# A change to a kernel

A Trainium2 kernel in Tile for eight cores. Each change is traced through the code before it is run; then its result is given, and at the end why.

## The inputs

From the reference program:

~~~python
D_MODEL = 1024
BATCH = 1
SEQ = 1024
DEPTH = 1
HEAD_DIM = 64
N_HEADS_DIL = 8
N_HEADS_SB = 8
D_DIL = N_HEADS_DIL * HEAD_DIM
D_SB = N_HEADS_SB * HEAD_DIM
D_MIX = D_DIL + D_SB
DILATION_PATTERNS = ((128, 1), (512, 4), (2048, 16))
SB_BLOCK = 128
N_GROUPS = 4
EXPERTS_PER_GROUP = 8
N_EXPERTS = N_GROUPS * EXPERTS_PER_GROUP
TOP_K = 2
D_FF_EXPERT = D_MODEL // 2
MOE_BLOCK = 128
NORM_EPS = 1e-6
kernel_name = "hymba_dilated_stickbreak_hmoe_block"
_drawn_inputs = setup_float32
def setup_float32(seed: int = 0) -> dict:
    key = jax.random.key(0)
    ks = jax.random.split(key, 16)
    d = D_MODEL
    def nrm(k, shape, std):
        return jax.random.normal(k, shape, jnp.float32) * std
    return {
        "x": nrm(ks[0], (BATCH, SEQ, d), 1.0),
        "c": nrm(ks[1], (BATCH, d), 1.0),
        "w_ada": nrm(ks[2], (DEPTH, d, 6 * d), 0.5 * d ** -0.5),
        "b_ada": nrm(ks[3], (DEPTH, 6 * d), 0.02),
        "g_mix": 1.0 + nrm(ks[4], (DEPTH, d), 0.02),
        "w_in": nrm(ks[5], (DEPTH, d, 3 * D_MIX), d ** -0.5),
        "g_dil_out": 1.0 + nrm(ks[6], (DEPTH, D_DIL), 0.02),
        "g_sb_out": 1.0 + nrm(ks[7], (DEPTH, D_SB), 0.02),
        "w_out": nrm(ks[8], (DEPTH, D_MIX, d), D_MIX ** -0.5),
        "g_ffn": 1.0 + nrm(ks[9], (DEPTH, d), 0.02),
        "w_group": nrm(ks[10], (DEPTH, d, N_GROUPS), d ** -0.5),
        "w_expert": nrm(ks[11], (DEPTH, d, N_EXPERTS), d ** -0.5),
        "w_gate": nrm(ks[12], (DEPTH, N_EXPERTS, d, D_FF_EXPERT), d ** -0.5),
        "w_up": nrm(ks[13], (DEPTH, N_EXPERTS, d, D_FF_EXPERT), d ** -0.5),
        "w_down": nrm(ks[14], (DEPTH, N_EXPERTS, D_FF_EXPERT, d), D_FF_EXPERT ** -0.5),
        "g_final": 1.0 + nrm(ks[15], (d,), 0.02),
    }
def setup_float32(seed=0):
    import zlib
    import numpy as np
    out = dict(_drawn_inputs(seed))
    spreads = {}
    factors = {'g_mix': 6.093, 'g_dil_out': 8.0, 'g_sb_out': 8.0, 'g_ffn': 6.319, 'g_final': 2.863}
    for name, (base, spread) in spreads.items():
        noise = np.random.default_rng([zlib.crc32(name.encode()), seed]).standard_normal(out[name].shape)
        drawn = base * np.exp(spread * noise) if base else spread * noise
        out[name] = __import__('jax').numpy.asarray(drawn.astype(out[name].dtype))
    for name, factor in factors.items():
        out[name] = (out[name] * factor).astype(out[name].dtype)
    return out
def setup_inputs():
    return {k: jnp.asarray(v).astype(jnp.bfloat16) for k, v in setup_float32(0).items()}
~~~

## The kernel

This version passes the check below. Parts that the changes do not touch are left out, as marked.

~~~python
import math
import ml_dtypes
import numpy as np
import concourse.bass as bass
from concourse import mybir
DT = mybir.dt
F32, F32R, BF16, FP16, I32 = DT.float32, DT.float32r, DT.bfloat16, DT.float16, DT.int32
ACTF = mybir.ActivationFunctionType
ALU = mybir.AluOpType
AX = mybir.AxisListType
GROUPS = [list(range(8))]
EPS = 1e-6
# ... lines 13 to 22 left out
def _log_scale():
    best = None
    for k in range(1024, 2048):
# ... lines 26 to 28 left out
        if best is None or err < best[0]:
            best = (err, a, b2, b3)
    return best[1:]
def _tables():
    a, b2, b3 = _log_scale()
    i = np.arange(128)
    dist = (7 - np.arange(8))[None, :, None] * 128 + i[:, None, None] - i[None, None, :]
    count = ((dist >= 0) & (dist <= 128)).astype(int)
    count += (dist >= 0) & (dist <= 512) & (dist % 4 == 0)
    count += (dist >= 0) & (dist % 16 == 0)
    far = np.float16(-30000.0)
    mask = np.select([count == 0, count == 1, count == 2], [far, np.float16(0), b2], b3).astype(np.float16)
    mask = mask.reshape(128, 1024)
    sbmask = np.where(i[None, :] >= i[:, None], far, np.float16(0)).astype(np.float16)
    ident = np.eye(128)
    ident_a = (ident * float(a)).astype(np.float16)
    upper = (i[:, None] < i[None, :]).astype(ml_dtypes.bfloat16)
    slots = np.broadcast_to(np.where(i < CAP, i, -9)[None, :], (128, 128)).astype(ml_dtypes.bfloat16)
    parts = [mask, sbmask, ident_a, upper, slots]
# ... lines 48 to 54 stand in the diff
    for r in range(8):
        for e in range(4):
            sel[r, 4 * r + e, e] = 1
    tok = np.ones((128, 8, 4, 3), np.float32)
    tok[..., 0] = i[:, None, None]
    tok[..., 1] = np.arange(8)[None, :, None]
    return c16.view(ml_dtypes.bfloat16), c32, alibi.astype(ml_dtypes.bfloat16), sel, tok.astype(ml_dtypes.bfloat16), ident.astype(ml_dtypes.bfloat16)
def kernel(tc, ins, outs):
    nc = tc.nc
    c16_np, c32_np, alibi_np, sel_np, tok_np, id_np = _tables()
    c16_d = nc.inline_tensor(c16_np)
    c32_d = nc.inline_tensor(c32_np)
    alibi_d = nc.inline_tensor(alibi_np)
# ... lines 68 to 70 left out
    pid = nc.sync.partition_id()
    h_dram = nc.dram_tensor("h_all", [1024, 1024], BF16)
    y_dram = nc.dram_tensor("y_all", [1152, 1024], BF16)
    with tc.sbuf_pool(name="keep", bufs=1) as kp, tc.psum_pool(name="pz", bufs=2) as pz, tc.psum_pool(name="ps", bufs=1) as ps:
        def wide(name="wide"):
            return pz.tile([128, 1024], F32, name=name, tag="wide")
        def bank(name, tag="acc", dt=F32):
            return ps.tile([128, 2048 // (4 if dt in (F32, F32R) else 2)], dt, name=name, tag=tag, bufs=2 if tag == "tp" else 1)
        def rsqrt(y, ms, t):
            nc.vector.tensor_scalar(t.bitcast(I32), ms.bitcast(I32), 1, None, op0=ALU.logical_shift_right)
            nc.vector.tensor_scalar(y.bitcast(I32), t.bitcast(I32), -1.0, 1597463007.0, op0=ALU.mult, op1=ALU.add)
            for _ in range(3):
                nc.vector.tensor_mul(t, y, y)
                nc.vector.scalar_tensor_tensor(t, t, -0.5, ms, op0=ALU.mult, op1=ALU.mult)
                nc.vector.scalar_tensor_tensor(y, t, 1.5, y, op0=ALU.add, op1=ALU.mult)
        def inv_rms(pool, name, ss, n, width):
            ms = pool.tile([128, width], F32, name=name + "_ms")
            t = pool.tile([128, width], F32, name=name + "_t")
            y = pool.tile([128, width], F32, name=name)
# ... lines 90 to 97 stand in the diff
            nc.sync.dma_start(out=wu[:], in_=ins["w_up"][0, e].rearrange("(t p) f -> p t f", p=128))
            nc.sync.dma_start(out=wd[:], in_=ins["w_down"][0, e].rearrange("(t p) f -> p t f", p=128))
# ... lines 100 to 106 stand in the diff
        upper = c16[:, 1280:1408]
# ... lines 108 to 113 stand in the diff
        nc.vector.memset(ones16[:], 1.0)
        ident_r = kp.tile([128, 128], F32R, name="ident_r")
        ones_r = kp.tile([64, 2], F32R, name="ones_r")
        nc.vector.tensor_copy(ones_r[:], ones32[0:64, 0:2])
        modT = kp.tile([128, 48], F32, name="modT")
        vT = kp.tile([128, 40], F32, name="vT")
        s_ffn = kp.tile([128, 8], F32, name="s_ffn")
        gate_mix = kp.tile([128, 1024], F32, name="gate_mix")
        gate_ffn = kp.tile([128, 1024], BF16, name="gate_ffn")
        x_own = kp.tile([128, 1024], BF16, name="x_own")
        xs1 = kp.tile([128, 1024], F32, name="xs1")
        w_out = kp.tile([128, 8, 1024], BF16, name="w_out")
        wr = kp.tile([128, 8, 36], BF16, name="wr")
        sel = kp.tile([32, 4], F32, name="sel")
        tok = kp.tile([128, 8, 4, 3], BF16, name="tok")
        gfin = kp.tile([128, 1024], BF16, name="gfin")
        wrs = kp.tile([128, 8, 36], F32, name="wrs")
        lb = kp.tile([128, 36], F32, name="lb")
        wta = kp.tile([32, 8, 128], F32, name="wta")
        qk = tc.alloc_tile_pool(name="qkv", bufs=1)
        o_mine = {"s": qk.tile([64, 8, 128], F32, name="o_s", tag="o")}
        qa = {h: qk.tile([128, 1024], BF16, name=f"qa_{h}", tag=f"qa_{h}") for h in "sd"}
        ka = {h: qk.tile([128, 1024], BF16, name=f"ka_{h}", tag=f"ka_{h}") for h in "sd"}
        kb = {h: qk.tile([128, 1024], BF16, name=f"kb_{h}", tag=f"kb_{h}") for h in "sd"}
        qb = {"s": qa["s"], "d": qk.tile([128, 1024], BF16, name="qb_d")}
        vs = qk.tile([128, 8, 128], F32R, name="vs", tag="vs")
        vd = qk.tile([128, 8, 128], F32R, name="vd")
# ... lines 141 to 148 stand in the diff
            wa_src = ins["w_ada"][0].rearrange("(t p) f -> p t f", p=128)
            row = lambda name, p: ins[name][0, :].rearrange("(t p) -> t p", p=p)
            xs = s0.tile([128, 8, 1024], BF16, name="xs")
            x_src = ins["x"][0].rearrange("(t p) d -> p t d", p=128)
            b6 = s0.tile([6, 128], BF16, name="b6")
            nc.sync.dma_start(out=v4[0:8, :], in_=row("c", 128))
            nc.scalar.dma_start(out=ident[:], in_=id_d[:, :])
            nc.sync.dma_start(out=wa[:, 0:4, :], in_=wa_src[:, 0:4, :])
# ... lines 157 to 165 stand in the diff
            nc.gpsimd.memset(qb["d"][64:128, :], 0.0)
            nc.gpsimd.memset(kb["d"][64:128, :], 0.0)
            nc.gpsimd.memset(qb["d"][64:96, :], 1.0)
            nc.sync.dma_start(out=c16[:], in_=c16_d[:, :])
            nc.sync.dma_start(out=v4[16:24, :], in_=row("g_ffn", 128))
# ... lines 171 to 176 stand in the diff
            ce = s0.tile([128, 8], F32, name="ce")
            nc.scalar.activation(ce[:], vT[:, 0:8], ACTF.Sigmoid)
            nc.vector.tensor_mul(ce[:], ce[:], vT[:, 0:8])
            chl = s0.tile([128, 8, 2], BF16, name="chl")
            nc.vector.tensor_copy(chl[:, :, 0], ce[:])
            nc.vector.tensor_sub(chl[:, :, 1], ce[:], chl[:, :, 0])
            mps = bank("mps")
# ... lines 184 to 186 left out
            mine = s0.tile([128, 6], F32, name="mine")
            mview = mps[:, 0:12].rearrange("p (b k) -> p b k", k=2)
            msum = s0.tile([128, 6], F32, name="msum")
            nc.vector.tensor_copy(msum[:], mview[:, :, 0])
            nc.vector.tensor_add(mine[:], mview[:, :, 1], msum[:])
            m6 = bank("m6", "op")
            nc.tensor.transpose(m6[0:6, 0:128], mine[:], ident32)
            mrow = s0.tile([6, 128], F32, name="mrow")
            nc.vector.tensor_add(mrow[:], m6[0:6, 0:128], b6[:])
            mall = s0.tile([6, 8, 128], F32, name="mall")
            with tc.collective(replica_groups=GROUPS, shared_outs=[mall[:]], sems=1) as cc:
# ... lines 198 to 204 stand in the diff
            nc.sync.dma_start(out=wr[:, :, 4:36], in_=ins["w_expert"][0].rearrange("(t p) g -> p t g", p=128))
            experts = [load_expert(kp, 0), load_expert(kp, 1)]
            nc.sync.dma_start(out=sel[:], in_=sel_d[bass.ds(pid, 1), :, :].rearrange("o r k -> (o r) k"))
            nc.sync.dma_start(out=tok[:], in_=tok_d[:, :, :, :])
            nc.sync.dma_start(out=gfin[:], in_=ins["g_final"][:].unsqueeze(0).to_broadcast([128, 1024]))
            mtp = bank("mtp", "op")
# ... lines 211 to 245 stand in the diff
            wl = s1.tile([128, 8, 384], BF16, name="wl")
            wflat = w[:].rearrange("p t j e -> p t (j e)")
# ... lines 248 to 277 stand in the diff
            b = bqk[:, g : g + 1]
            nc.scalar.activation(qa[h][lo, sl], f[lo, :], ACTF.Identity, bias=b[lo])
            nc.scalar.activation(ka[h][hi, sl], f[hi, :], ACTF.Identity, bias=b[hi])
            nc.vector.scalar_tensor_tensor(qa[h][hi, sl], f[lo, :], b[lo], qa[h][lo, sl], op0=ALU.add, op1=ALU.subtract)
# ... lines 282 to 310 stand in the diff
            n = 128 * (i + 1)
            z = wide("z")
            q = slice(128 * i, 128 * i + 128)
            for a in range(0, n, 512):
                b = min(a + 512, n)
                last = b == n
                nc.tensor.matmul(z[:, a:b], qa[head][:, q], ka[head][:, a:b], start=True, stop=False)
                nc.tensor.matmul(z[:, a:b], qb[head][:, q], kb[head][:, a:b], start=False, stop=head == "s" and not last)
                if head == "d":
                    m0 = 128 * (7 - i)
                    nc.tensor.matmul(z[:, a:b], ident_a, mask[:, m0 + a : m0 + b], start=False, stop=True)
                elif last:
                    nc.tensor.matmul(z[:, n - 128 : n], ident_a, sbmask, start=False, stop=True)
            state["z", head, i] = z
        def weights(head, i):
            n = 128 * (i + 1)
            z = state.pop(("z", head, i))
            wt = at.tile([128, 1024], F32R, name="wt", tag="wt", bufs=3)
            if head == "d":
                nm = at.tile([128, 1], F32, name="nm", tag="nm", bufs=4)
                nc.vector.tensor_reduce(nm[:], z[:, 0:n], AX.X, ALU.max, negate=True)
                nc.scalar.activation(wt[:, 0:n], z[:, 0:n], ACTF.Exp, bias=nm[:], accum_out=den[:, i : i + 1])
                nc.vector.reciprocal(den[:, i : i + 1], den[:, i : i + 1])
# ... lines 334 to 357 stand in the diff
            op = state["op", head]
            c = 128 * (i - i0)
            for j in range(i + 1):
                nc.tensor.matmul(op[:, c : c + 128], vv[head][:, j, :], pT[:, j, :], start=j == 0, stop=j == i)
            if i != grp[-1]:
                return
# ... lines 364 to 377 stand in the diff
                (recv,) = cc.sems
                inc = cc.remote_dma_broadcast_einops(dst, src, remote_sem=recv, rearrange="R p S f -> S p R f")
                cc.wait_inc(recv, inc, acquire=[dst])
        def mix_operands(oa, sq, og, oh, ol, g0):
            nc.scalar.activation(sq[:], oa[:], ACTF.Square)
            gain = lambda o: vT[0:64, g0 + o : g0 + 8 : 2].unsqueeze(2).to_broadcast([64, 4, 128])
            nc.vector.tensor_mul(og[0:64], oa[:, 0:8:2, :], gain(0))
            nc.vector.tensor_mul(og[64:128], oa[:, 1:8:2, :], gain(1))
            nc.scalar.copy(oh[:], og[:])
            nc.vector.tensor_sub(ol[:], og[:], oh[:])
        def mix_scale(name, pool, sq, tag):
            sp = bank("sp", tag)
            for r in range(8):
                nc.tensor.matmul(sp[:, 0:2], sq[:, r, :], ones_r[:], start=r == 0, stop=r == 7)
            return inv_rms(pool, name, sp[:, 0:1], 512, 1)
        def project_out(dst, oh, ol, j0, sl):
            for k, oo in enumerate((oh, ol)):
                for j in range(4):
                    nc.tensor.matmul(dst, oo[:, j, :], w_out[:, j0 + j, sl], start=k == 0 and j == 0, stop=k == 1 and j == 3)
# ... lines 397 to 415 left out
        def after_s():
            oa_s = qk.tile([64, 8, 128], F32, name="oa_s", tag="vs")
            exchange(oa_s[:], o_mine["s"][:])
            state["oa_s"] = oa_s
        def stickbreak_half():
            sq_s = at.tile([64, 8, 128], F32R, name="sq_s", tag="kpt", bufs=2)
            og_s = qk.tile([128, 4, 128], F32, name="og_s", tag="qa_s")
            oh_s = qk.tile([128, 4, 128], BF16, name="oh_s", tag="ka_s")
            ol_s = qk.tile([128, 4, 128], BF16, name="ol_s", tag="kb_s")
            mix_operands(state["oa_s"], sq_s, og_s, oh_s, ol_s, 32)
            rs_s = mix_scale("rs_s", at, sq_s, "acc")
            for hf in range(2):
                sl = slice(512 * hf, 512 * hf + 512)
                ys_p = bank("ys_p")
                project_out(ys_p[:], oh_s, ol_s, 4, sl)
                nc.vector.scalar_tensor_tensor(xs1[:, sl], ys_p[:], rs_s[:], gate_mix[:, sl], op0=ALU.mult, op1=ALU.mult)
                nc.vector.tensor_add(xs1[:, sl], xs1[:, sl], x_own[:, sl])
# ... lines 433 to 470 stand in the diff
        og_d = mo.tile([128, 4, 128], F32, name="og_d")
        oh_d = mo.tile([128, 4, 128], BF16, name="oh_d")
        ol_d = mo.tile([128, 4, 128], BF16, name="ol_d")
        mix_operands(oa_d, sq_d, og_d, oh_d, ol_d, 24)
        x1 = xs1
        xt = mo.tile([128, 512], F32, name="xt", bufs=2)
        ss2 = mo.tile([128, 2], F32, name="ss2")
        junk2 = mo.tile([128, 512], F32, name="junk2", bufs=2)
        x1T = mo.tile([128, 8, 128], F32, name="x1T")
        yp1 = wide("yp1")
        for hf in range(2):
            sl = slice(512 * hf, 512 * hf + 512)
            project_out(yp1[:, sl], oh_d, ol_d, 0, sl)
            if hf == 0:
                rs_d = mix_scale("rs_d", mo, sq_d, "op")
            nc.vector.scalar_tensor_tensor(xt[:], yp1[:, sl], rs_d[:], gate_mix[:, sl], op0=ALU.mult, op1=ALU.mult)
            nc.vector.tensor_add(x1[:, sl], xt[:], xs1[:, sl])
            nc.scalar.activation(junk2[:], x1[:, sl], ACTF.Square, accum_out=ss2[:, hf : hf + 1])
            tp = bank("tp", "tp")
            for k in range(4):
                nc.tensor.transpose(tp[:, 128 * k : 128 * k + 128], x1[:, 512 * hf + 128 * k : 512 * hf + 128 * k + 128], ident32)
            nc.scalar.copy(x1T[:, 4 * hf : 4 * hf + 4, :], tp[:].rearrange("p (k q) -> p k q", k=4))
# ... lines 493 to 504 stand in the diff
        lg = mo.tile([128, 36], F32, name="lg")
        nc.vector.scalar_tensor_tensor(lg[:], lp[:, 0:36], r2[:], lb[:], op0=ALU.mult, op1=ALU.add)
        gm = mo.tile([128, 1], F32, name="gm")
        nc.vector.tensor_reduce(gm[:], lg[:, 0:4], AX.X, ALU.max)
# ... lines 509 to 511 left out
        nc.vector.tensor_scalar(ngm[:], gm[:], -1.0, None, op0=ALU.mult)
        nc.scalar.activation(ge[:], lg[:, 0:4], ACTF.Exp, bias=ngm[:], accum_out=gs[:])
        pen = mo.tile([128, 4], F32, name="pen")
        nc.vector.tensor_scalar(pen[:], lg[:, 0:4], gm[:], -1e30, op0=ALU.is_lt, op1=ALU.mult)
        le = mo.tile([128, 32], F32, name="le")
        nc.vector.tensor_tensor(le[:].rearrange("p (g e) -> p g e", g=4), lg[:, 4:36].rearrange("p (g e) -> p g e", g=4), pen[:].unsqueeze(2).to_broadcast([128, 4, 8]), ALU.add)
# ... lines 518 to 520 left out
        nc.vector.tensor_scalar(nm1[:], top[:, 0:1], -1.0, None, op0=ALU.mult)
        e2 = mo.tile([128, 1], F32, name="e2")
        nc.scalar.activation(e2[:], top[:, 1:2], ACTF.Exp, bias=nm1[:])
        ee = mo.tile([128, 32], F32, name="ee")
        nc.scalar.activation(ee[:], le[:], ACTF.Exp, bias=nm1[:])
        den = mo.tile([128, 1], F32, name="den")
        nc.vector.scalar_tensor_tensor(den[:], e2[:], 1.0, gs[:], op0=ALU.add, op1=ALU.mult)
        nc.vector.reciprocal(den[:], den[:])
        wt32 = mo.tile([128, 32], F32, name="wt32")
        nc.vector.scalar_tensor_tensor(wt32[:], le[:], top[:, 1:2], ee[:], op0=ALU.is_ge, op1=ALU.mult)
        nc.vector.tensor_scalar(wt32[:], wt32[:], den[:], None, op0=ALU.mult)
        wtp = bank("wtp", "op")
        nc.tensor.transpose(wtp[0:32, 0:128], wt32[:], ident32)
        wtm = mo.tile([32, 128], F32, name="wtm")
        nc.vector.tensor_copy(wtm[:], wtp[0:32, 0:128])
        warm = mo.tile([1, 1], F32, name="warm")
        nc.scalar.activation(warm[:], wt32[0:1, 0:1], ACTF.Silu)
        with tc.collective(replica_groups=GROUPS, shared_outs=[wta[:]], sems=1) as cc:
# ... lines 539 to 544 stand in the diff
        wp = bank("wp")
        for c in range(8):
            nc.tensor.matmul(wp[:, 4 * c : 4 * c + 4], wta[:, c, :], sel[:], start=True, stop=True)
        info = mo.tile([128, 8, 4, 5], BF16, name="info")
# ... lines 549 to 561 left out
        pp = bank("pp", "op")
# ... lines 563 to 575 left out
        def run_round(pool, most):
            posb = pool.tile([128, 8, 4], BF16, name="posb")
            nc.vector.tensor_copy(posb[:], pos[:])
            for e in range(4):
# ... lines 580 to 586 left out
                row = pool.tile([128, 1], F32, name="row", tag="row", bufs=min(most, 4))
# ... lines 588 to 608 left out
                wg, wu, wd = experts[e]
# ... lines 610 to 620 left out
                for hf in range(2):
                    sl = slice(512 * hf, 512 * hf + 512)
                    yw = bank("yw", "acc")
                    for f in range(4):
                        nc.tensor.matmul(yw[:], hT[:, f, :], wd[:, f, sl], start=f == 0, stop=f == 3)
                    if hf:
                        nc.scalar.activation(y[:, sl], yw[:], ACTF.Copy, scale=wslot[:])
                    else:
                        nc.vector.tensor_scalar(y[:, sl], yw[:], wslot[:], None, op0=ALU.mult)
                nc.gpsimd.indirect_dma_start(out=y_dram[:, :], out_offset=bass.IndirectOffsetOnAxis(ap=dst_row[:], axis=0), in_=y[:], in_offset=None, compute_op=ALU.add)
        run_round(mo, 4)
        n_extra = nc.values_load(extra[0:1, 0:1], min_val=0, max_val=1024 // CAP)
        with tc.If(n_extra > 0):
            with tc.For_i(0, n_extra, 1):
                nc.vector.tensor_scalar(posf, posf, -float(CAP), None, op0=ALU.add)
                with tc.sbuf_pool(name="again", bufs=1) as again:
                    run_round(again, 1)
        yall = mo.tile([128, 8, 1024], BF16, name="yall", tag="big")
        with tc.collective(replica_groups=GROUPS, shared_outs=[yall[:]], shared_ins=[y_dram[:, :]], sems=1) as cc:
            (recv,) = cc.sems
            inc = cc.remote_dma_broadcast_einops(yall[:], y_dram[0:1024, :].rearrange("(s p) f -> p s f", p=128), remote_sem=recv, rearrange="R p S f -> S p R f")
            cc.wait_inc(recv, inc, acquire=[yall[:]], acquire_for_writing=[y_dram[:, :]])
# ... lines 643 to 654 stand in the diff
        nc.vector.tensor_add(ss3s[:], ss3[:, 0:1], ss3[:, 1:2])
        r3 = inv_rms(mo, "r3", ss3s[:], 1024, 1)
        fin = mo.tile([128, 1024], BF16, name="fin")
        nc.vector.scalar_tensor_tensor(fin[:], x2[:], r3[:], gfin[:], op0=ALU.mult, op1=ALU.mult)
        every = mo.tile([128, 8, 1024], BF16, name="every", tag="big")
        with tc.collective(replica_groups=GROUPS, shared_outs=[every[:]], sems=1) as cc:
            (recv,) = cc.sems
            inc = cc.remote_dma_broadcast_einops(every[:], fin[:], remote_sem=recv, repeat="R p f -> S p R f")
            cc.wait_inc(recv, inc, acquire=[every[:]])
        for j in range(4):
            (nc.sync if j % 2 else nc.scalar).dma_start(out=outs[0][0].rearrange("(r p) f -> p r f", p=128)[:, 2 * j : 2 * j + 2, :], in_=every[:, 2 * j : 2 * j + 2, :])
        mo.release()
        ex.release()
~~~

## The check

Each version is built for the chip and then run in the instruction-level simulator with its race detector on. The run must end, and the outputs must be finite and agree with the reference within bounds. A version can fail by a data race, a semaphore race, a deadlock, NaN or inf, wrong values, a read of memory that it has not written, or a refusal by the build. The simulator fills memory that was never written with NaN and refuses most reads of bytes that still belong to an earlier tile. Tile gives a tile its slot at its first write; tiles of one tag take their slots in the order in which the code first writes them, while other ready work may be reordered; a deadlock over slots is found when the kernel is built.

## Change 1, to the kernel above

~~~diff
--- before.py
+++ after.py
@@ -48,7 +48,10 @@
     c16 = np.concatenate([np.ascontiguousarray(t).view(np.uint16) for t in parts], axis=1)
     spare = np.zeros((128, 1), np.float32)
     spare[:, 0] = 1024 + i
-    c32 = np.concatenate([ident.astype(np.float32), spare], axis=1).astype(np.float32)
+    step = np.eye(128, k=1) - ident
+    carry = np.zeros((128, 128))
+    carry[127, 0] = 1
+    c32 = np.concatenate([ident, spare, step, carry], axis=1).astype(np.float32)
     pos = np.arange(1024)
     alibi = np.stack([np.stack([2.0 ** -(r + 1) * (pos // 128) * 128, 2.0 ** -(r + 1) * (pos % 128)]) for r in range(8)])
     sel = np.zeros((8, 32, 4), np.float32)
@@ -90,8 +93,10 @@
             nc.vector.tensor_scalar(ms[:], ss, 1.0 / n, EPS, op0=ALU.mult, op1=ALU.add)
             rsqrt(y[:], ms[:], t[:])
             return y
-        def load_expert(pool, e):
+        def load_expert(pool, e, after=None):
             wg = pool.tile([128, 8, 512], BF16, name=f"wg{e}")
+            if after is not None:
+                nc.gpsimd.tensor_copy(wg[0 : after.shape[0], 0, 0:1], after)
             wu = pool.tile([128, 8, 512], BF16, name=f"wu{e}")
             wd = pool.tile([128, 4, 1024], BF16, name=f"wd{e}")
             nc.sync.dma_start(out=wg[:], in_=ins["w_gate"][0, e].rearrange("(t p) f -> p t f", p=128))
@@ -100,7 +105,7 @@
             return wg, wu, wd
         ident = kp.tile([128, 128], BF16, name="ident")
         c16 = kp.tile([128, c16_np.shape[1]], BF16, name="c16")
-        c32 = kp.tile([128, 129], F32, name="c32")
+        c32 = kp.tile([128, 385], F32, name="c32")
         mask = c16[:, 0:1024].bitcast(FP16)
         sbmask = c16[:, 1024:1152].bitcast(FP16)
         ident_a = c16[:, 1152:1280].bitcast(FP16)
@@ -108,6 +113,7 @@
         slots = c16[:, 1408:1536]
         ident32 = c32[:, 0:128]
         spare = c32[:, 128:129]
+        step, carry = c32[:, 129:257], c32[:, 257:385]
         ones32 = kp.tile([128, 64], F32, name="ones32")
         nc.vector.memset(ones32[:], 1.0)
         ones16 = kp.tile([128, 128], BF16, name="ones16")
@@ -141,8 +147,8 @@
         vv = {"s": vs, "d": vd}
         oa_d = qk.tile([64, 8, 128], F32, name="oa_d")
         pr1 = tc.alloc_tile_pool(name="proj", bufs=1, side="right")
-        with tc.sbuf_pool(name="st0", bufs=1) as s0:
-            s1 = pr1
+        s0 = tc.alloc_tile_pool(name="st0", bufs=1)
+        if True:
             v4 = s0.tile([40, 128], BF16, name="v4")
             nc.vector.memset(v4[:], 0.0)
             wa = s0.tile([128, 8, 768], BF16, name="wa")
@@ -157,9 +163,8 @@
             nc.scalar.dma_start(out=wa[:, 4:8, :], in_=wa_src[:, 4:8, :])
             nc.sync.dma_start(out=c32[:], in_=c32_d[:, :])
             nc.sync.dma_start(out=b6[:], in_=row("b_ada", 128))
+            nc.sync.dma_start(out=v4[8:16, :], in_=row("g_mix", 128))
             nc.scalar.dma_start(out=xs[:, 0:4, :], in_=x_src[:, 0:4, :])
-            nc.sync.dma_start(out=xs[:, 4:8, :], in_=x_src[:, 4:8, :])
-            nc.sync.dma_start(out=v4[8:16, :], in_=row("g_mix", 128))
             w = s0.tile([128, 8, 6, 64], BF16, name="w")
             for j, off in enumerate((1536, 2048, 0, 512, 1024, 2560)):
                 nc.sync.dma_start(out=w[:, :, j, :], in_=ins["w_in"][0, :, bass.ds(pid * 64 + off, 64)].rearrange("(t p) e -> p t e", p=128))
@@ -171,6 +176,17 @@
             nc.sync.dma_start(out=v4[24:32, 0:64], in_=row("g_dil_out", 64))
             nc.sync.dma_start(out=v4[32:40, 0:64], in_=row("g_sb_out", 64))
             nc.sync.dma_start(out=kb["d"][64:66, :], in_=alibi_d[bass.ds(pid, 1), :, :].rearrange("o r k -> (o r) k"))
+            s1 = pr1
+            xT = s1.tile([128, 8, 1024], BF16, name="xT")
+            ss = s0.tile([128, 8], F32, name="ss")
+            junk = s0.tile([128, 1024], BF16, name="junk")
+            def turn(t):
+                xp = bank("xp", "tp", BF16)
+                for k in range(8):
+                    nc.tensor.transpose(xp[:, 128 * k : 128 * k + 128], xs[:, t, 128 * k : 128 * k + 128], ident[:])
+                nc.vector.tensor_copy(xT[:, :, 128 * t : 128 * t + 128], xp[:].rearrange("p (k q) -> p k q", k=8))
+            manual = tc.manual_schedule(engines={mybir.EngineType.PE})
+            manual.__enter__()
             vps = bank("vps", "op", BF16)
             nc.tensor.transpose(vps[:, 0:8], v4[0:8, :], ident[0:8, 0:8])
             nc.vector.tensor_copy(vT[:, 0:8], vps[:, 0:8])
@@ -198,7 +214,21 @@
                 (recv,) = cc.sems
                 inc = cc.remote_dma_broadcast_einops(mall[:], mrow[:], remote_sem=recv, repeat="R p f -> S p R f")
                 cc.wait_inc(recv, inc, acquire=[mall[:]])
-            nc.vector.tensor_copy(w_out[0:6, 0, 0:1], mall[:, 0, 0:1])
+            nc.gpsimd.tensor_copy(xs[0:6, 4, 0:1], mrow[:, 0:1])
+            nc.sync.dma_start(out=xs[:, 4:8, :], in_=x_src[:, 4:8, :])
+            nc.vector.tensor_copy(ident_r[:], ident32)
+            vps1 = bank("vps1", "acc", BF16)
+            nc.tensor.transpose(vps1[:, 0:16], v4[0:16, :], ident[0:16, 0:16])
+            nc.vector.tensor_copy(vT[:, 8:16], vps1[:, 8:16])
+            for t in range(4):
+                turn(t)
+                nc.scalar.activation(junk[:], xs[:, t, :], ACTF.Square, accum_out=ss[:, t : t + 1])
+            nc.gpsimd.tensor_copy(w_out[0:6, 0, 0:1], mall[:, 0, 0:1])
+            nc.sync.dma_start(out=c16[:], in_=c16_d[:, :])
+            nc.sync.dma_start(out=kb["d"][64:66, :], in_=alibi_d[bass.ds(pid, 1), :, :].rearrange("o r k -> (o r) k"))
+            nc.sync.dma_start(out=v4[16:24, :], in_=row("g_ffn", 128))
+            nc.sync.dma_start(out=v4[24:32, 0:64], in_=row("g_dil_out", 64))
+            nc.sync.dma_start(out=v4[32:40, 0:64], in_=row("g_sb_out", 64))
             nc.sync.dma_start(out=w_out[:], in_=ins["w_out"][0].rearrange("(j p) d -> p j d", p=128))
             nc.sync.dma_start(out=x_own[:], in_=ins["x"][0, bass.ds(pid * 128, 128), :])
             nc.sync.dma_start(out=wr[:, :, 0:4], in_=ins["w_group"][0].rearrange("(t p) g -> p t g", p=128))
@@ -211,35 +241,6 @@
             for r in range(8):
                 nc.tensor.transpose(mtp[:, 6 * r : 6 * r + 6], mall[:, r, :], ident32[0:6, 0:6])
             nc.vector.tensor_copy(modT[:], mtp[:, 0:48])
-            vps1 = bank("vps1", "acc", BF16)
-            nc.tensor.transpose(vps1[:, 0:16], v4[0:16, :], ident[0:16, 0:16])
-            nc.vector.tensor_copy(vT[:, 8:16], vps1[:, 8:16])
-            vps2 = bank("vps2", "acc", BF16)
-            nc.tensor.transpose(vps2[:, 0:40], v4[:], ident[0:40, 0:40])
-            nc.vector.tensor_copy(vT[:, 16:40], vps2[:, 16:40])
-            nc.vector.tensor_copy(ident_r[:], ident32)
-            xT = s1.tile([128, 8, 1024], BF16, name="xT")
-            ss = s0.tile([128, 8], F32, name="ss")
-            junk = s0.tile([128, 1024], BF16, name="junk")
-            for t in range(8):
-                nc.scalar.activation(junk[:], xs[:, t, :], ACTF.Square, accum_out=ss[:, t : t + 1])
-                xp = bank("xp", "tp", BF16)
-                for k in range(8):
-                    nc.tensor.transpose(xp[:, 128 * k : 128 * k + 128], xs[:, t, 128 * k : 128 * k + 128], ident)
-                nc.vector.tensor_copy(xT[:, :, 128 * t : 128 * t + 128], xp[:].rearrange("p (k q) -> p k q", k=8))
-            rstd = inv_rms(s1, "rstd", ss[:], 1024, 8)
-            rtp = bank("rtp", "op")
-            nc.tensor.transpose(rtp[0:8, 0:128], rstd[:], ident32)
-            rrow = s0.tile([8, 128], F32, name="rrow")
-            nc.vector.tensor_copy(rrow[:], rtp[0:8, 0:128])
-            half = s0.tile([128, 1], F32, name="half")
-            nc.gpsimd.memset(half[:], 1.0)
-            nc.gpsimd.memset(half[0:64, :], 0.125)
-            rb = wide("rb")
-            for t in range(8):
-                nc.tensor.matmul(rb[:, 128 * t : 128 * t + 128], ident32[0:8, t : t + 1].to_broadcast([8, 128]), rrow[:], start=True, stop=True)
-            rbc = s1.tile([128, 1024], F32, name="rbc")
-            nc.vector.tensor_scalar(rbc[:], rb[:], half[:], None, op0=ALU.mult)
             s_mix = s0.tile([128, 8], F32, name="s_mix")
             nc.vector.scalar_tensor_tensor(s_mix[:], modT[:, 8:16], 1.0, vT[:, 8:16], op0=ALU.add, op1=ALU.mult)
             wh = s1.tile([128, 8, 384], BF16, name="wh")
@@ -248,30 +249,20 @@
             for t in range(8):
                 nc.scalar.activation(wh[:, t, :], wflat[:, t, :], ACTF.Copy, scale=s_mix[:, t : t + 1])
                 nc.vector.scalar_tensor_tensor(wl[:, t, :], wflat[:, t, :], s_mix[:, t : t + 1], wh[:, t, :], op0=ALU.mult, op1=ALU.subtract)
-            shl = s0.tile([128, 8, 2], BF16, name="shl")
-            nc.vector.tensor_copy(shl[:, :, 0], modT[:, 0:8])
-            nc.vector.tensor_sub(shl[:, :, 1], modT[:, 0:8], shl[:, :, 0])
-            bps = bank("bps")
-            for g in range(2):
-                for t in range(8):
-                    nc.tensor.matmul(bps[:, 2 * g : 2 * g + 2], wflat[:, t, 128 * g : 128 * g + 128], shl[:, t, :], start=t == 0, stop=t == 7)
+            rbc = s1.tile([128, 1024], F32, name="rbc")
             bqk = s1.tile([128, 2], F32, name="bqk")
-            bsum = s0.tile([128, 2], F32, name="bsum")
-            bview = bps[:, 0:4].rearrange("p (g k) -> p g k", k=2)
-            nc.vector.tensor_copy(bsum[:], bview[:, :, 0])
-            nc.vector.tensor_add(bqk[:], bview[:, :, 1], bsum[:])
-            nc.vector.tensor_scalar(bqk[:], bqk[:], half[:], None, op0=ALU.mult)
-            bvp = bank("bvp", "op")
-            for t in range(8):
-                for k in range(2):
-                    nc.tensor.matmul(bvp[:, 0:128], shl[:, t, k : k + 1].to_broadcast([128, 128]), wflat[:, t, 256:384], start=t == 0 and k == 0, stop=t == 7 and k == 1)
             bv = s1.tile([128, 128], F32, name="bv")
-            nc.vector.tensor_copy(bv[:], bvp[:, 0:128])
-        def project(g, h, hf, qp):
-            sl = slice(512 * hf, 512 * hf + 512)
+            rstd = s1.tile([128, 8], F32, name="rstd")
+            half = s0.tile([128, 1], F32, name="half")
+            nc.gpsimd.memset(half[:], 1.0)
+            nc.gpsimd.memset(half[0:64, :], 0.125)
+        def contract(g, hf, qp):
             for t in range(8):
                 for k, ww in enumerate((wh, wl)):
-                    nc.tensor.matmul(qp, ww[:, t, 128 * g : 128 * g + 128], xT[:, t, sl], start=t == 0 and k == 0, stop=t == 7 and k == 1)
+                    nc.tensor.matmul(qp, ww[:, t, 128 * g : 128 * g + 128], xT[:, t, 512 * hf : 512 * hf + 512], start=t == 0 and k == 0, stop=t == 7 and k == 1)
+                    yield
+        def evict(g, h, hf, qp):
+            sl = slice(512 * hf, 512 * hf + 512)
             f = pr1.tile([128, 512], F32, name="qkf", tag="qkf", bufs=2)
             nc.vector.tensor_mul(f[:], qp, rbc[:, sl])
             lo, hi = slice(0, 64), slice(64, 128)
@@ -282,29 +273,93 @@
             if h == "s":
                 nc.vector.scalar_tensor_tensor(kb[h][hi, sl], f[hi, :], b[hi], ka[h][hi, sl], op0=ALU.add, op1=ALU.subtract)
                 nc.vector.tensor_copy(kb[h][lo, sl], kb[h][hi, sl])
+                nc.vector.tensor_copy(ka[h][lo, sl], ka[h][hi, sl])
             else:
                 nc.vector.scalar_tensor_tensor(kb[h][lo, sl], f[hi, :], b[hi], ka[h][hi, sl], op0=ALU.add, op1=ALU.subtract)
-                nc.vector.tensor_copy(qb[h][lo, sl], qa[h][lo, sl])
-            nc.vector.tensor_copy(ka[h][lo, sl], ka[h][hi, sl])
+                nc.gpsimd.tensor_copy(qb[h][lo, sl], qa[h][lo, sl])
+                nc.gpsimd.tensor_copy(ka[h][lo, sl], ka[h][hi, sl])
+        def norms(hf):
+            tt = slice(4 * hf, 4 * hf + 4)
+            ms = s0.tile([128, 4], F32, name="ms", tag="ms", bufs=2)
+            mt = s0.tile([128, 4], F32, name="mt", tag="mt", bufs=2)
+            nc.vector.tensor_scalar(ms[:], ss[:, tt], 1.0 / 1024, EPS, op0=ALU.mult, op1=ALU.add)
+            rsqrt(rstd[:, tt], ms[:], mt[:])
+            rtp = bank("rtp", "op")
+            nc.tensor.transpose(rtp[0:4, 0:128], rstd[:, tt], ident32)
+            rrow = s0.tile([4, 128], F32, name="rrow", tag="rrow", bufs=2)
+            nc.vector.tensor_copy(rrow[:], rtp[0:4, 0:128])
+            rb = bank("rb")
+            for t in range(4):
+                nc.tensor.matmul(rb[:, 128 * t : 128 * t + 128], ident32[0:4, t : t + 1].to_broadcast([4, 128]), rrow[:], start=True, stop=True)
+            nc.vector.tensor_scalar(rbc[:, 512 * hf : 512 * hf + 512], rb[:], half[:], None, op0=ALU.mult)
+        def biases():
+            shl = s0.tile([128, 8, 2], BF16, name="shl")
+            nc.vector.tensor_copy(shl[:, :, 0], modT[:, 0:8])
+            nc.vector.tensor_sub(shl[:, :, 1], modT[:, 0:8], shl[:, :, 0])
+            bps = bank("bps", "op")
+            for g in range(2):
+                for t in range(8):
+                    nc.tensor.matmul(bps[:, 2 * g : 2 * g + 2], wflat[:, t, 128 * g : 128 * g + 128], shl[:, t, :], start=t == 0, stop=t == 7)
+            bsum = s0.tile([128, 2], F32, name="bsum")
+            bview = bps[:, 0:4].rearrange("p (g k) -> p g k", k=2)
+            nc.vector.tensor_copy(bsum[:], bview[:, :, 0])
+            nc.vector.tensor_add(bqk[:], bview[:, :, 1], bsum[:])
+            nc.vector.tensor_scalar(bqk[:], bqk[:], half[:], None, op0=ALU.mult)
+            bvp = bank("bvp", "op")
+            for t in range(8):
+                for k in range(2):
+                    nc.tensor.matmul(bvp[:, 0:128], shl[:, t, k : k + 1].to_broadcast([128, 128]), wflat[:, t, 256:384], start=t == 0 and k == 0, stop=t == 7 and k == 1)
+            nc.vector.tensor_copy(bv[:], bvp[:, 0:128])
         qp = wide("qp")
+        for _ in contract(0, 0, qp[:, 0:512]):
+            pass
+        norms(0)
+        biases()
+        evict(0, "s", 0, qp[:, 0:512])
+        for t in range(4, 8):
+            turn(t)
+            nc.scalar.activation(junk[:], xs[:, t, :], ACTF.Square, accum_out=ss[:, t : t + 1])
+        for _ in contract(0, 1, qp[:, 512:1024]):
+            pass
+        norms(1)
+        evict(0, "s", 1, qp[:, 512:1024])
+        vp = wide("vp")
+        vlast = qk.tile([64, 8], F32, name="vlast")
+        vf = pr1.tile([128, 8, 128], F32, name="vf")
         for hf in range(2):
-            project(0, "s", hf, qp[:, 512 * hf : 512 * hf + 512])
-        vp = wide("vp")
-        for hf in range(2):
+            tt = slice(4 * hf, 4 * hf + 4)
             for t in range(4 * hf, 4 * hf + 4):
                 for k in range(8):
                     nc.tensor.matmul(vp[:, 128 * t : 128 * t + 128], xT[:, k, 128 * t : 128 * t + 128], wh[:, k, 256:384], start=k == 0, stop=False)
                     nc.tensor.matmul(vp[:, 128 * t : 128 * t + 128], xT[:, k, 128 * t : 128 * t + 128], wl[:, k, 256:384], start=False, stop=k == 7)
-            vf = pr1.tile([128, 4, 128], F32, name="vf", tag="vf", bufs=2)
-            for t in range(4):
-                c = 4 * hf + t
-                nc.vector.scalar_tensor_tensor(vf[:, t, :], vp[:, 128 * c : 128 * c + 128], rstd[:, c : c + 1], bv[:], op0=ALU.mult, op1=ALU.add)
+                nc.vector.scalar_tensor_tensor(vf[:, t, :], vp[:, 128 * t : 128 * t + 128], rstd[:, t : t + 1], bv[:], op0=ALU.mult, op1=ALU.add)
+            nc.scalar.copy(vd[:, tt, 64:128], vf[:, tt, 0:64])
+            nc.gpsimd.tensor_sub(vd[:, tt, 0:64], vf[:, tt, 0:64], vd[:, tt, 64:128].bitcast(F32))
+        def steps(hf):
             tt = slice(4 * hf, 4 * hf + 4)
-            nc.scalar.copy(vs[:, tt, 64:128], vf[:, :, 64:128])
-            nc.vector.tensor_sub(vs[:, tt, 0:64], vf[:, :, 64:128], vs[:, tt, 64:128].bitcast(F32))
-            nc.scalar.copy(vd[:, tt, 64:128], vf[:, :, 0:64])
-            nc.gpsimd.tensor_sub(vd[:, tt, 0:64], vf[:, :, 0:64], vd[:, tt, 64:128].bitcast(F32))
+            dv = bank("dv")
+            nc.tensor.matmul(dv[:, 0:256], step, vf[:, tt, 64:128], start=True, stop=False)
+            first = 0 if hf else 1
+            nc.tensor.matmul(dv[:, 64 * first : 256], carry, vf[:, 4 * hf + first - 1 : 4 * hf + 3, 64:128], start=False, stop=True)
+            dvv = dv[:, 0:256].rearrange("p (t e) -> p t e", t=4)
+            nc.scalar.copy(vs[:, tt, 64:128], dvv)
+            nc.vector.tensor_sub(vs[:, tt, 0:64], dvv, vs[:, tt, 64:128].bitcast(F32))
+        def ends():
+            vl = bank("vl", "op")
+            for t in range(8):
+                nc.tensor.matmul(vl[0:64, t : t + 1], vf[:, t, 64:128], ident32[:, 127:128], start=True, stop=True)
+            nc.vector.tensor_copy(vlast[:], vl[0:64, 0:8])
+        steps(0)
+        steps(1)
+        ends()
+        vps2 = bank("vps2", "acc", BF16)
+        nc.tensor.transpose(vps2[:, 0:40], v4[:], ident[0:40, 0:40])
+        nc.vector.tensor_copy(vT[:, 16:40], vps2[:, 16:40])
+        s0.release()
         at = tc.alloc_tile_pool(name="att", bufs=1)
+        zero16 = at.tile([128, 1024], BF16, name="zero16", tag="otmp", bufs=2)
+        nc.gpsimd.memset(zero16[:], 0.0)
+        nc.sync.dma_start(out=y_dram[:, :].rearrange("(t p) d -> p t d", p=128), in_=zero16[:].unsqueeze(1).to_broadcast([128, 9, 1024]))
         den = at.tile([128, 8], F32, name="den_d")
         state = {}
         def scores(head, i):
@@ -334,24 +389,24 @@
             else:
                 kpt = at.tile([128, 1024], F32, name="kpt", tag="kpt", bufs=2)
                 nc.scalar.activation(kpt[:, 0:n], z[:, 0:n], ACTF.Sigmoid, scale=-1.0)
-                pr = at.tile([128, 1032], F32, name="pr", tag="pr", bufs=2)
-                nc.gpsimd.memset(pr[:, n : n + 1], 1.0)
-                nc.vector.tensor_tensor_scan(pr[:, 0:n][:, ::-1], kpt[:, 0:n][:, ::-1], kpt[:, 0:n][:, ::-1], 1.0, ALU.mult, ALU.min)
-                nc.gpsimd.tensor_tensor(wt[:, 0:n], pr[:, 1 : n + 1], pr[:, 0:n], ALU.subtract)
+                nc.vector.tensor_tensor_scan(wt[:, 0:n][:, ::-1], kpt[:, 0:n][:, ::-1], kpt[:, 0:n][:, ::-1], 1.0, ALU.mult, ALU.min)
             state["w", head, i] = wt
-        def values(head, i, grp):
+        def flip(head, i):
             wt = state.pop(("w", head, i))
-            pT = at.tile([128, 8, 128], F32R, name="pT", tag="pT", bufs=2)
+            pT = at.tile([128, 8, 128], F32R, name="pT", tag="pT", bufs=3)
             for k0 in range(0, i + 1, 4):
                 kn = min(4, i + 1 - k0)
                 tp = bank("tp", "tp")
                 for k in range(kn):
                     nc.tensor.matmul(tp[:, 128 * k : 128 * k + 128], wt[:, 128 * (k0 + k) : 128 * (k0 + k) + 128], ident_r[:], start=True, stop=True)
                 src = tp[:, 0 : 128 * kn].rearrange("p (k q) -> p k q", k=kn)
-                if (head == "s") == (k0 == 0):
+                if head == "d" and k0 == 0:
                     nc.vector.tensor_copy(pT[:, k0 : k0 + kn, :], src)
                 else:
                     nc.scalar.copy(pT[:, k0 : k0 + kn, :], src)
+            state["p", head, i] = pT
+        def values(head, i, grp):
+            pT = state.pop(("p", head, i))
             i0, m = min(grp), len(grp)
             if i == grp[0]:
                 state["op", head] = bank("op", "op")
@@ -364,14 +419,17 @@
             n = 128 * m
             dst = o_mine[head][:, i0 : i0 + m, :].rearrange("p s q -> p (s q)")
             tmp = at.tile([64, 512], F32, name="otmp", tag="otmp", bufs=2)
-            nc.scalar.copy(tmp[:, 0:n], op[64:128, 0:n])
             if head == "d":
+                nc.scalar.copy(tmp[:, 0:n], op[64:128, 0:n])
                 rd = bank("rd")
                 for k in range(m):
                     nc.tensor.matmul(rd[0:64, 128 * k : 128 * k + 128], den[:, i0 + k : i0 + k + 1].to_broadcast([128, 64]), ident32, start=True, stop=True)
                 nc.vector.tensor_add(tmp[:, 0:n], op[0:64, 0:n], tmp[:, 0:n])
                 nc.vector.tensor_mul(dst, rd[0:64, 0:n], tmp[:, 0:n])
             else:
+                for k in range(m):
+                    sl = slice(128 * k, 128 * k + 128)
+                    nc.scalar.activation(tmp[:, sl], op[64:128, sl], ACTF.Identity, bias=vlast[:, i0 + k : i0 + k + 1])
                 nc.vector.tensor_add(dst, op[0:64, 0:n], tmp[:, 0:n])
         def exchange(dst, src):
             with tc.collective(replica_groups=GROUPS, shared_outs=[dst], sems=1) as cc:
@@ -433,38 +491,41 @@
         def project_d():
             for hf in range(2):
                 qp2 = bank("qp2")
-                project(1, "d", hf, qp2[:])
+                yield from contract(1, hf, qp2[:])
+                evict(1, "d", hf, qp2[:])
         def prefetch():
             pr1.release()
             ex = tc.alloc_tile_pool(name="ex", bufs=1, side="right")
-            experts.extend([load_expert(ex, 2), load_expert(ex, 3)])
-            zero16 = at.tile([128, 1024], BF16, name="zero16", tag="otmp", bufs=2)
-            nc.gpsimd.memset(zero16[:], 0.0)
-            nc.sync.dma_start(out=y_dram[:, :].rearrange("(t p) d -> p t d", p=128), in_=zero16[:].unsqueeze(1).to_broadcast([128, 9, 1024]))
+            for e in (2, 3):
+                experts.append(load_expert(ex, e, state["oa_s"][:, 0, 0:1]))
             return ex
         groups = {"s": ([0, 1, 2, 3], [4, 5, 6, 7]), "d": ([7, 6, 5, 4], [3, 2], [1, 0])}
         order = [(h, i, g) for h in "sd" for g in groups[h] for i in g]
         ex = None
+        filler = project_d()
         scores(*order[0][:2])
         scores(*order[1][:2])
+        weights(*order[0][:2])
         for b, (h, i, g) in enumerate(order):
-            weights(h, i)
-            if b == 5:
-                project_d()
-            if b + 2 < len(order):
+            if b + 1 < len(order):
+                weights(*order[b + 1][:2])
+            if b + 2 < len(order) and h == "s":
                 scores(*order[b + 2][:2])
-            if b > 0:
-                values(*order[b - 1])
-            if b == 8:
+            flip(h, i)
+            if b + 2 < len(order) and h == "d":
+                scores(*order[b + 2][:2])
+            for _ in range(6):
+                next(filler, None)
+            values(h, i, g)
+            if b == 7:
                 after_s()
                 o_mine["d"] = qk.tile([64, 8, 128], F32, name="o_d", tag="o")
                 ex = prefetch()
             if b == 9:
                 gate_rows()
-            if b == 12:
-                stickbreak_half()
-        values(*order[-1])
         exchange(oa_d[:], o_mine["d"][:])
+        stickbreak_half()
+        manual.__exit__(None, None, None)
         at.release()
         mo = tc.alloc_tile_pool(name="cst", bufs=1)
         sq_d = mo.tile([64, 8, 128], F32R, name="sq_d")
@@ -493,12 +554,6 @@
         ss2s = mo.tile([128, 1], F32, name="ss2s")
         nc.vector.tensor_add(ss2s[:], ss2[:, 0:1], ss2[:, 1:2])
         r2 = inv_rms(mo, "r2", ss2s[:], 1024, 1)
-        xn = mo.tile([128, 1024], BF16, name="xn")
-        nc.vector.tensor_scalar(xn[:], x1[:], r2[:], None, op0=ALU.mult)
-        with tc.collective(replica_groups=GROUPS, shared_outs=[h_dram[:, :]], sems=1) as cc:
-            (recv,) = cc.sems
-            inc = cc.remote_dma_broadcast_einops(h_dram[:, :], xn[:], remote_sem=recv, repeat="R p f -> S (R p) f")
-            cc.wait_inc(recv, inc, acquire=[h_dram[:, :]])
         lp = bank("lp")
         for t in range(8):
             nc.tensor.matmul(lp[:, 0:36], x1T[:, t, :], wrs[:, t, :], start=t == 0, stop=t == 7)
@@ -539,6 +594,13 @@
             (recv,) = cc.sems
             inc = cc.remote_dma_broadcast_einops(wta[:], wtm[:], remote_sem=recv, repeat="R p f -> S p R f")
             cc.wait_inc(recv, inc, acquire=[wta[:]])
+        xn = mo.tile([128, 1024], BF16, name="xn")
+        nc.vector.tensor_copy(xn[0:32, 0:1], wtm[:, 0:1])
+        nc.vector.tensor_scalar(xn[:], x1[:], r2[:], None, op0=ALU.mult)
+        with tc.collective(replica_groups=GROUPS, shared_outs=[h_dram[:, :]], sems=1) as cc:
+            (recv,) = cc.sems
+            inc = cc.remote_dma_broadcast_einops(h_dram[:, :], xn[:], remote_sem=recv, repeat="R p f -> S (R p) f")
+            cc.wait_inc(recv, inc, acquire=[h_dram[:, :]])
         mo.release()
         qk.release()
         mo = tc.alloc_tile_pool(name="moe", bufs=1)
@@ -643,12 +705,11 @@
         x2 = mo.tile([128, 1024], F32, name="x2")
         ss3 = mo.tile([128, 2], F32, name="ss3")
         sq3 = mo.tile([128, 512], BF16, name="sq3")
-        ysum = wide("ysum")
         for hf in range(2):
             sl = slice(512 * hf, 512 * hf + 512)
-            for r in range(8):
-                nc.tensor.matmul(ysum[:, sl], ident[:], yall[:, r, sl], start=r == 0, stop=r == 7)
-            nc.vector.tensor_mul(x2[:, sl], ysum[:, sl], gate_ffn[:, sl])
+            for n in (4, 2, 1):
+                nc.vector.tensor_add(yall[:, 0:n, sl], yall[:, 0:n, sl], yall[:, n : 2 * n, sl])
+            nc.vector.tensor_mul(x2[:, sl], yall[:, 0, sl], gate_ffn[:, sl])
             nc.vector.tensor_add(x2[:, sl], x2[:, sl], x1[:, sl])
             nc.scalar.activation(sq3[:], x2[:, sl], ACTF.Square, accum_out=ss3[:, hf : hf + 1])
         ss3s = mo.tile([128, 1], F32, name="ss3s")
~~~

### Trace

1. The hunks in order.
 - `_tables`, `c32`: gains `step` and `carry`, 129 to 385 columns.
 - `load_expert(after)`: a GpSimd write into `wg` ahead of its DMA.
 - `st0`: becomes an allocated pool with a late `release()`.
 - Loads: xs[4:8] is delayed; `c16`, `kb["d"][64:66]` and `v4[16:40]` are loaded a second time; `g_mix` moves earlier.
 - `manual_schedule` on PE, from `vps` to after `stickbreak_half`.
 - Norms and biases become functions; `rb` moves from "wide" to "acc", `bps` to "op".
 - `project` splits into `contract` (a generator) and `evict`; two d copies go to GpSimd.
 - `vf` becomes one [128,8,128] tile; `steps`, `ends` and `vlast` are new; `vs` now holds differences.
 - `weights`: the scan writes `wt` directly and `pr` is gone. `values` splits into `flip` and `values`; `pT` bufs=3; `vlast` is an activation bias.
 - The main loop is reordered, and the zero fill of `y_dram` is earlier.
 - The h broadcast follows the `wta` collective.
 - The final sum over ranks is done by VectorE on bf16 `yall`.

2. Does the new stick-breaking algebra give the old result? Old weight: w_j = P_{j+1} - P_j, with P_n = 1. Summation by parts gives sum w_j v_j = v_{n-1} + sum P_j (v_{j-1} - v_j), with v_{-1} = 0. `step = np.eye(128, k=1) - ident` as lhsT gives out[m] = v[m-1] - v[m], and for m = 0 gives -v[0]. `carry[127, 0] = 1` adds row 127 of the previous block to row 0. For hf=0, first=1: output dv[:,64:256] (192 columns) from `vf[:, 0:3, 64:128]` (3×64). For hf=1, first=0: dv[:,0:256] from `vf[:, 3:7]`. Blocks 1 to 7 get predecessors 0 to 6; block 0 gets none. The algebra is correct.

3. Is the tail term right? n = 128(i+1), so v_{n-1} is row 127 of block i. `ends` uses lhsT `vf[:, t, 64:128]` and rhs `ident32[:,127:128]`, giving vl[0:64,t] = v[127,t,:]. The use is `bias=vlast[:, i0 + k : i0 + k + 1]` on columns 128k, which is block i0+k. For s groups [0..3] and [4..7], i0 is 0 and 4. Masked keys have kpt = sigmoid(+large) = 1, so P = 1 exactly there and the differences telescope. The scan order is unchanged; it stores P for 0..n-1 and P_n = 1 is in the bias.

4. Does rounding P to F32R lose the result? P is rounded relatively, as w was, and multiplies differences of about 1.4 |v|; P falls geometrically and masked ones are exact. `vs` keeps its high and low halves, and `vlast` is F32. The error grows by a small factor only.

5. PSUM flags in `steps`: the first matmul has start=True on 0:256 and sets those bits; the second has start=False on a subset and adds. Columns 0:64 for hf=0 are simply finished. The skill's PSUM page says stop has no effect. In `ends`, eight one-column groups each use start=True; only bits are cleared and nothing accumulates later. Bank legality: [128,256] F32 is 1 KiB.

6. Operand legality. `nc.vector.tensor_sub(vs[:, tt, 0:64], dvv, ...)` has one PSUM input, which is allowed. `tmp = Identity(op[64:128] + vlast)` runs on ScalarE: input PSUM partitions 64 to 127, bias SBUF partitions 0 to 63, output 0 to 63. The refusal over unequal start partitions that the Trainium skill's VectorE page describes covers Vector ops with SBUF inputs; for ScalarE the Trainium skill does not say. This stays a small risk. `nc.gpsimd.tensor_copy(ka[h][lo, sl], ka[h][hi, sl])` shifts 64 partitions inside SBUF. No PSUM is involved, and the GPSIMD page's stale-read warning concerns consecutive Pool instructions without a wait. `ka[hi]` is written by ScalarE and Tile adds that wait. The scan's F32R output is 4 bytes and goes to matmul with `ident_r`, as d's activation output does.

7. Does the filler finish before `pr1.release()`? `contract` yields 16 times per half, so 33 calls finish both evictions. Six calls per iteration: b=0..4 make 30, and b=5 reaches 33. `prefetch` is at b=7. The first d scores are issued at b=6 (b+2=8), after the second `evict` has been traced at b=5. So qa, ka, kb and qb of d are complete in program order.

8. PE order is now fixed; can a slot cycle form? "op": vps, m6, mtp, rtp, bps, bvp, rtp, vl, each emptied by a copy that needs only earlier PE work. "acc": mps, vps1, rb, rb, dv, dv, vps2, likewise. "wide" (2): qp, vp, z0 after `evict`, z1 after vf. Loop, b=0: `weights(1)` is traced after `weights(0)`; scores(2) takes z0's slot, then flip(0). Middle, b=7: weights(8), flip(7), scores(9) in the slot freed by weights(7), values(7). Last, b=15: flip and values only. qp2 holds "acc" for b=0..5, when s values use no "acc"; the second qp2 waits on the first's `evict`, which needs only earlier matmuls. `rd` comes at b=11, 13 and 15. `gate_rows` is partly left out; at b=9 one wide slot holds z11 and the other is freed by weights(10), both non-PE releases, and "op" was held there before too. No cycle appears.

9. Rotations: `wt` bufs=3 with at most two alive; `pT` bufs=3 consumed at once. `oa_s` takes the "vs" slot after values(s,7); `o_d` takes "o" after the exchange reads it. `prefetch` reads `state["oa_s"][:, 0, 0:1]`, shape [64,1], set by `after_s()` just before; `wg[0:64, 0, 0:1]` matches. The DMA then overwrites the whole `wg`.

10. Reads before writes. xs[0:6,4,0:1] gets a stub from `mrow`, then the DMA fills xs[:,4:8], then turn(4). ss[:,0:4] is written before norms(0), ss[:,4:8] before norms(1). `v4[8:16]` precedes vps1; rows 16:40 precede vps2. The duplicate loads write identical bytes and are tracked, with the kb memset before both. `half` is written before norms and bqk; `bv` before vf. `rb` uses `ident32[0:4, t]` and rrow[0:4], matching 4 blocks of tokens per half. `s0.release()` follows every use of v4, half and w; later `evict` uses bqk and rbc from pr1.

11. Space in the first phase, bytes per partition. keep: 43180 + experts 49152 = 92332. qk: 4096 + 14336 + 8192 + 4096 + 32 = 30752. pr1: 12288 + 16384 + 4096 + 4096 + 4096 + about 552 = 41512. s0: 256 + 12288 + 16384 + 256 + 6144 + 512 + 4096 + 2048 + 1024 + about 500 = about 43500. The total is about 208100 of about 212992, so near 4.9 KB remain; 32-byte padding takes a few hundred. Attention phase: 92332 + 30752 + ex 49152 = 172236; `at` is 12288 + 8192 + 12288 + 4096 + about 260 = 37124, giving 209360 plus whatever `gate_rows` holds. The older `at` was 4160 larger, against 1056 of growth elsewhere. That phase is looser than before.

12. Tail. `xn` gets a [32,1] stub, then is fully overwritten, then broadcast; `r2`, `x1` and `mo` are still live. `yall` adds are in place on identical ranges, so the overlap is exact. Each token has two experts, so at most two rank slabs are nonzero, and one bf16 rounding is added. `every` shares "big" with `yall` and waits for its last reader. The zero fill of `y_dram` comes earlier than the accumulating scatter, in tracked DRAM, and `zero16` at 2048 bytes matches "otmp".

13. Weighing. No fault is established. The riskiest new access is the set of differences in `vs` with `vlast`, closed by the index check of `carry` against `vf[:, 4 * hf + first - 1 : 4 * hf + 3, 64:128]`. The remaining doubts are the ScalarE bias at another start partition, the GpSimd partition shift, and manual PE order against unseen `gate_rows`. The forecast is a pass.

Verdict before the run: it passes the check (chance of passing: 77 in 100).

### Result

The version passed the check.

## Why change 1 passed

A near version read memory that it had not written, or went out of bounds:

~~~text
concourse.bass_interp.WorkerFailure: Worker process crashed during simulation: 1 (exit code 1), 2 (exit code 1), 3 (exit code 1), 4 (exit code 1), 5 (exit code 1), 6 (exit code 1), 7 (exit code 1), 8 (exit code 1)
Worker 1 raised RuntimeError: Attempt to read data for sbuf tensor vT_122 (id: 14) accessed memory that's uninitialized
(The other workers' errors are in this exception's `raised`, and on stderr.)
~~~

From that version to this one:

~~~diff
--- before.py
+++ after.py
@@ -353,4 +353,7 @@
         steps(1)
         ends()
+        vps2 = bank("vps2", "acc", BF16)
+        nc.tensor.transpose(vps2[:, 0:40], v4[:], ident[0:40, 0:40])
+        nc.vector.tensor_copy(vT[:, 16:40], vps2[:, 16:40])
         s0.release()
         at = tc.alloc_tile_pool(name="att", bufs=1)
~~~

One easy place to break was columns 16:40 of `vT`. The change removes `nc.tensor.transpose(vps2[:, 0:40], v4[:], ident[0:40, 0:40])` and its copy from beside the `vps1` block, and the `g_ffn`, `g_dil_out` and `g_sb_out` rows of `v4` are now loaded again after the first collective. Something later must still fill `vT[:, 16:40]`. Here the three `vps2` lines stand after `ends()` and before `s0.release()`, so `v4` is still allocated, the reloads precede them in the code, and the copy precedes the first later reader.

The near version differs only by lacking those three lines. Its `vT` then holds columns 0:8 (from `vps`) and 8:16 (from `vps1`) and nothing else. `mix_operands` reads `vT[0:64, g0 + o : g0 + 8 : 2]` with g0 = 32 for s and 24 for d, columns that nobody wrote. The message names `vT_122` as uninitialized; it does not name the instruction, and a `g_ffn` read of columns 16:24 in left-out lines comes before the `gain` reads in the code.

The rule comes from the check and the message: for most reads, a tile's bytes must be written before they are read, and a tile written in part stays unwritten elsewhere.

On a chip. No chip run of this version is shown, and a pass in the simulator leaves that open.

The trace in hindsight. Step 10 decided it, but thinly: "rows 16:40 precede vps2" covers the loads, while no step names the readers of `vT[:, 16:40]` or says that the removed copy is replaced. Step 13's "riskiest new access is the set of differences in `vs`" is not where the near version broke; that was `vT`. Step 8's "z1 after vf" is loose but holds: z1 takes the slot of `vp`. Its order for b=7 is false: `order[7]` still has h equal to "s", so scores(9) is issued before flip(7), not after it; the slot it names, freed by weights(7), is right, and no cycle follows. Step 11's s0 items sum to 43508 and its total to 208104, agreeing with "about". The pass settles, for build and simulator, the ScalarE bias at another start partition, the GpSimd shift by 64 partitions and the manual PE order. Step 8 rested partly on left-out `gate_rows` lines and step 11 on its unseen tiles.

To carry over. When a change moves a block that fills part of a tile, list every column range of that tile, its one writer and its first reader, and check that the moved writer still precedes that reader and still has its source allocated.
